# A change to a kernel

A Trainium2 kernel in raw Bass. Each change is traced through the code before it is run; then its result is given, and at the end why.

## The inputs

From the reference program:

~~~python
D_MODEL = 1024
BATCH = 1
SEQ = 128
DEPTH = 2
DEC_BATCH = 1
DEC_SEQ = 1024
PAST_LEN = 128
GRID_W = 64
HEAD_DIM = 64
H_ATTN = 6
KV_ATTN = 2
H_MLSTM = 4
H_NBHD = 6
D_FF = 4 * D_MODEL
Q_BLOCK = 128
MLSTM_CHUNK = 64
NA_ROWS = 8
NA_COLS = 16
ROPE_THETA = 10000.0
EPS = 1e-6
N_MOD = 6
W_ATTN = H_ATTN * HEAD_DIM
W_KV = KV_ATTN * HEAD_DIM
W_MLSTM = H_MLSTM * HEAD_DIM
W_NBHD = H_NBHD * HEAD_DIM
MIX_WIDTH = W_ATTN + W_MLSTM + W_NBHD
N_GATES = 4 * H_MLSTM
IN_SPLITS = (W_ATTN, W_KV, W_KV, W_MLSTM, W_MLSTM, W_MLSTM, W_MLSTM, N_GATES, W_NBHD, W_NBHD, W_NBHD)
IN_WIDTH = sum(IN_SPLITS)
kernel_name = "hybrid_diffusion_gqa_mlstm_natten_step"
~~~

The reference program's inputs, by name, type and shape:

~~~text
x_prompt: float32 [1, 128, 1024]
x_sample: float32 [1, 1024, 1024]
c: float32 [1, 1024]
cache_k_attn: float32 [1, 2, 128, 2, 64]
cache_v_attn: float32 [1, 2, 128, 2, 64]
cache_k_nbhd: float32 [1, 2, 128, 6, 64]
cache_v_nbhd: float32 [1, 2, 128, 6, 64]
state_mlstm_C: float32 [1, 2, 2, 4, 64, 64]
state_mlstm_n: float32 [1, 2, 2, 4, 64]
state_mlstm_m: float32 [1, 2, 2, 4]
c_ctx: float32 [1024]
w_ada: float32 [2, 1024, 6144]
b_ada: float32 [2, 6144]
g_pre_mix: float32 [2, 1024]
g_post_mix: float32 [2, 1024]
g_pre_ffn: float32 [2, 1024]
g_post_ffn: float32 [2, 1024]
w_in: float32 [2, 1024, 2832]
q_norm_attn: float32 [2, 64]
k_norm_attn: float32 [2, 64]
mlstm_gate_bias: float32 [2, 16]
mlstm_out_norm: float32 [2, 4, 64]
nbhd_rel_bias: float32 [2, 6, 15, 31]
w_out: float32 [2, 1024, 1024]
w_ffn_up: float32 [2, 1024, 4096]
w_ffn_down: float32 [2, 4096, 1024]
~~~

## The kernel

This version passes the check below. Parts that the changes do not touch are left out, as marked.

~~~python
from contextlib import ExitStack
import concourse.bass as bass
import concourse.mybir as mybir
import numpy as np
ALU = mybir.AluOpType
ACT = mybir.ActivationFunctionType
AX = mybir.AxisListType
F32 = mybir.dt.float32
F32R = mybir.dt.float32r
P = 128
D = 1024
KD = D // P
DEPTH = 2
LAT = 8
NT = LAT + 1
PROMPT = LAT
TOK = NT * P
CTX_SLOT = 8
PROMPT_SLOT = 9
NSLOT = 10
HD = 64
# ... lines 22 to 29 left out
OFF_A, OFF_B, OFF_C = 0, 640, 1680
# ... lines 31 to 33 left out
VA = HD + 1
# ... lines 35 to 37 left out
BIAS_U = 18
BIAS_DR = 20
BIAS_W = 2 * GRID_W - 1
# ... lines 41 to 44 left out
def key_slot(t):
    return PROMPT_SLOT if t == PROMPT else t
def shape_constants():
    f = np.float32
    ident = np.eye(P, dtype=f)
# ... lines 50 to 87 left out
        self.eng, self.sem, self.n = eng, sem, 0
# ... lines 89 to 92 left out
def build(nc, I, O):
    sems = {}
    with ExitStack() as ctx:
        sem_stack = ExitStack()
        dve_step = act_step = pool_step = None
        def sem(name):
            if name not in sems:
                sems[name] = sem_stack.enter_context(nc.semaphore(name))
            return sems[name]
        def open_section():
            nonlocal dve_step, act_step, pool_step
            dve_step = Steps(nc.vector, sem("dve_steps"))
            act_step = Steps(nc.scalar, sem("act_steps"))
# ... lines 106 to 115 left out
        def sb(name, shape, stack=ctx, dtype=F32):
            return stack.enter_context(nc.sbuf_tensor(name, shape, dtype))
        def dram(name, shape):
            return nc.dram_tensor(name, shape, F32, kind="Internal").ap()
        ps = ctx.enter_context(nc.psum_tensor("ps", [P, 8, 512], F32))
        psf = ps[:, :, :].rearrange("p b n -> p (b n)")
        x_dram = dram("x_residual", (TOK, D))
# ... lines 123 to 125 left out
        ident = sb("ident_sb", [P, P])
# ... lines 127 to 134 left out
        modT = sb("modT", [P, 4, KD, 2])
        gate = sb("gate", [P, 2, 2, D])
        mix = sb("mix", [P, NT, D])
        small = sb("small", [P, 256])
        with nc.Block() as block:
            @block.sync
            def _(sp):
# ... lines 142 to 145 left out
                sp.dma_start(x_dram[0:LAT * P, :], I["x_sample"]).then_inc(sem("residual_copied"), 16)
                sp.dma_start(x_dram[LAT * P:TOK, :], I["x_prompt"]).then_inc(sem("residual_copied"), 16)
# ... lines 148 to 154 left out
            def _(pool):
                pool.memset(ones[:, :], 1.0)
                pool.memset(small[:, :], 0.0)
                pool.memset(minus_half[:, :], -0.5)
            @block.scalar
            def _(act):
                act.dma_start(condT[:, :, :], I["condT"]).then_inc(sem("cond_loaded"), 16)
                act.wait_ge(sem("cond_loaded"), 16)
                act.activation(cond_e[:, :, :], condT[:, :, :], ACT.Exp, scale=-1.0).then_inc(sem("cond_exp"), 1)
            @block.vector
            def _(dve):
                step = Steps(dve, sem("silu_steps"))
                dve.wait_ge(sem("cond_exp"), 1)
                step(dve.tensor_scalar(cond_e[:, :, :], cond_e[:, :, :], 1.0, None, ALU.add))
                step(dve.reciprocal(cond_e[:, :, :], cond_e[:, :, :]))
                step(dve.tensor_tensor(condT[:, :, :], condT[:, :, :], cond_e[:, :, :], ALU.mult))
# ... lines 171 to 177 stand in the diff
                    sp.dma_start(ring[:, c, :, 0:n], w_in[:, :, o:o + n]).then_inc(sem("next_w_loaded"), 16)
                sp.wait_ge(sem("next_w_loaded"), 16 * len(cuts))
            def load_c_weights(sp, pair):
                for m in range(3):
# ... lines 182 to 184 left out
            class Modulation:
                CHUNK = 256
                HALVES = CHUNK // P
                def __init__(self, tag, vectors, w, own):
                    self.tag, self.w, self.ring = tag, w, w.shape[1]
                    self.chunks = [(v, q) for v in vectors for q in range(D // self.CHUNK)]
# ... lines 191 to 201 left out
                def sem(self, name):
                    return sem(f"{self.tag}_{name}")
# ... lines 204 to 282 left out
            def input_norm():
                AHEAD = 4
                with ExitStack() as own:
                    mods = Modulation("mix_mods", (0, 1), sb("w_ada_ring", [P, 4, KD, Modulation.CHUNK], own), own)
                    x = sb("in_x", [P, NT, D], own)
                    junk = sb("in_junk", [P, D], own)
                    ssq, rstd = small[:, 0:NT], small[:, NT:2 * NT]
                    def turned_to(t, k):
                        at = t % 2 * 1024 + k * P
                        return psf[:, at:at + P]
                    with nc.Block() as block:
                        @block.sync
                        def _(sp):
                            mods.load_gain(sp)
                            for t in range(NT):
                                if t == AHEAD:
                                    for c in range(mods.n):
                                        mods.load(sp, c)
                                sp.dma_start(x[:, t, :], x_dram[t * P:(t + 1) * P, :]).then_inc(sem(f"in_x_loaded{t}"), 16)
                            load_cuts(sp, A_CUTS[:1])
                        @block.tensor
                        def _(pe):
                            for c in range(mods.n):
                                mods.tensor_step(pe, c)
                            for t in range(NT):
                                pe.wait_ge(sem("in_normed"), t + 1)
                                if t >= 2:
                                    pe.wait_ge(sem("in_modulated_dve"), t - 1)
                                    pe.wait_ge(sem("in_modulated_act"), t - 1)
                                for k in range(KD):
                                    mm = pe.transpose(turned_to(t, k), x[:, t, k * P:(k + 1) * P], ident[:, :])
                                mm.then_inc(sem("in_turned"), 1)
                        @block.scalar
                        def _(act):
# ... lines 317 to 325 left out
                            for t in range(NT):
# ... lines 327 to 330 left out
                                for k in range(4, KD):
                                    a = act.activation(hT[:, k, t * P:(t + 1) * P], turned_to(t, k), ACT.Identity,
                                                       bias=modT[:, 0, k, c:c + 1], scale=modT[:, 1, k, c:c + 1])
                                a.then_inc(sem("in_modulated_act"), 1)
                        @block.gpsimd
                        def _(pool):
                            for t in range(NT):
                                pool.wait_ge(sem("in_squared"), t + 1)
                                pool_step(pool.tensor_scalar(rstd[:, t:t + 1], ssq[:, t:t + 1], 1.0 / D, EPS, ALU.mult, ALU.add))
                                pool.tensor_tensor(rstd[:, t:t + 1], rstd[:, t:t + 1], minus_half[:, 0:1], ALU.pow).then_inc(sem("in_rstd"), 1)
                        @block.vector
                        def _(dve):
                            def normalise(t):
                                dve.wait_ge(sem("in_rstd"), t + 1)
                                dve.tensor_scalar(x[:, t, :], x[:, t, :], rstd[:, t:t + 1], None, ALU.mult).then_inc(sem("in_normed"), 1)
                            for t in range(AHEAD):
                                normalise(t)
                            dve.wait_ge(mods.sem("chunk_done"), mods.n)
                            for t in range(NT):
                                c = 1 if t == PROMPT else 0
                                dve.wait_ge(sem("in_turned"), t + 1)
                                for k in range(4):
                                    a = dve.tensor_scalar(hT[:, k, t * P:(t + 1) * P], turned_to(t, k), modT[:, 1, k, c:c + 1], modT[:, 0, k, c:c + 1],
                                                          ALU.mult, ALU.add)
                                a.then_inc(sem("in_modulated_dve"), 1)
                                if t + AHEAD < NT:
# ... lines 357 to 491 stand in the diff
                P_sb = sb(f"{tag}_probs", [P, 2, NT * P], own)
                PT = sb(f"{tag}_probsT", [P, 2, NT * P], own)
                Ssb = sb(f"{tag}_scores", [P, 2, n_bias_cols], own) if n_bias_cols else None
                biased = sb(f"{tag}_bias_tiles", [P, 2, n_bias_cols], own) if n_bias_cols else None
                nmax = small[:, 64:68]
                den = small[:, 68:72]
                rden = small[:, 72:76]
# ... lines 499 to 509 left out
                turned, pv_done, out_done = sem(f"{tag}_probs_turned"), sem(f"{tag}_pv_done"), sem(f"{tag}_out_done")
# ... lines 511 to 518 left out
                def PTp(i, k, z):
                    at = (i % 2 * 3 + k // 3) * 512 + k % 3 * P
# ... lines 521 to 523 left out
                def tensor(pe):
# ... lines 525 to 531 left out
                    def turn(i):
                        pe.wait_ge(exp_done, i + 1)
                        for gi, e, n, a, b in units[i]["groups"]:
                            for k in range(a, b):
                                mm = pe.transpose(PTp(i, k, k + 1), P_sb[:, i % 2, k * P:(k + 1) * P], ident[:, :])
                            mm.then_inc(turned, 1)
# ... lines 538 to 564 left out
                def scalar(act):
                    def exp(i):
# ... lines 567 to 571 left out
                        act.activation(P_sb[:, i % 2, 0:n], src, ACT.Exp, bias=nmax[:, i % 4:i % 4 + 1],
                                       accum_out=den[:, i % 4:i % 4 + 1]).then_inc(exp_done, 1)
# ... lines 574 to 607 left out
            def mixer_a():
                with ExitStack() as own:
                    Z = sb("a_z", [P, NT, 512], own)
                    QK = sb("a_qkT", [P, 4, NSLOT * P], own)
                    V = sb("a_v", [P, NSLOT, P], own)
                    g = sb("a_g", [P, 8, HD], own)
                    ctx_k = sb("a_ctx_k", [P, P], own)
                    with ExitStack() as inner:
# ... lines 616 to 618 left out
                        zr = sb("a_zr", [P, 2, 512], inner)
# ... lines 620 to 624 left out
                        with nc.Block() as block:
                            @block.sync
                            def _(sp):
# ... lines 628 to 630 left out
                                sp.dma_start(V[:, CTX_SLOT, :], I["cache_v_attn"][l]).then_inc(sem("a_ctx_v_loaded"), 16)
# ... lines 632 to 636 left out
                                sp.wait_ge(sem("a_normed"), NT)
                                sp.dma_start(O["new_k_attn"][l], Z[:, PROMPT, 384:512]).then_inc(sem("a_cache_stored"), 16)
                                sp.wait_ge(sem("a_v_copied"), NT)
# ... lines 640 to 645 stand in the diff
                                    for t in range(NT):
                                        j = c * NT + t
                                        if j >= 4:
                                            pe.wait_ge(sem("a_projected_copied"), j - 3)
                                        for k in range(KD):
# ... lines 651 to 689 stand in the diff
                                    if t >= 1:
                                        u = t - 1
                                        pool.wait_ge(sem("a_squares_summed"), t)
                                        pool_step(pool.tensor_scalar(rs[:, u, :], ss[:, u, :], 1.0 / HD, EPS, ALU.mult, ALU.add))
                                        pool.tensor_tensor(rs[:, u, :], rs[:, u, :], minus_half[:, 0:8], ALU.pow).then_inc(sem("a_rstd"), 1)
                            @block.vector
                            def _(dve):
                                dve.wait_ge(sem("a_g_loaded"), 8 * 16)
                                dve.wait_ge(sem("a_rotary_loaded"), 32)
                                dve_step(dve.tensor_scalar(g[:, 0:6, :], g[:, 0:6, :], SCALE, None, ALU.mult))
                                def norm_and_rotate(t):
                                    z = Z[:, t, :].rearrange("p (h d) -> p h d", d=HD)
                                    dve.wait_ge(sem("a_rstd"), t + 1)
                                    dve_step(dve.tensor_tensor(z, z, rs[:, t, :].unsqueeze(2).to_broadcast([P, 8, HD]), ALU.mult))
                                    dve.tensor_tensor(z, z, g[:, :, :], ALU.mult).then_inc(sem("a_normed"), 1)
                                    dve.wait_ge(sem("a_normed"), t + 1)
                                    if t >= 2:
                                        dve.wait_ge(sem("a_qk_turned"), t - 1)
                                    outq = zr[:, t % 2, 0:384].rearrange("p (g n d) -> p n g d", n=2, d=HD)
                                    outk = zr[:, t % 2, 384:512]
                                    if t == PROMPT:
                                        dve_step(dve.tensor_copy(outq, Z[:, t, 0:384].rearrange("p (n g d) -> p n g d", n=2, d=HD)))
                                        dve.tensor_copy(outk, Z[:, t, 384:512]).then_inc(sem("a_rotated"), 1)
# ... lines 713 to 723 left out
                                    dve.tensor_tensor(outk, r1[:, t % 2, 384:512], r2[:, 384:512], ALU.add).then_inc(sem("a_rotated"), 1)
# ... lines 725 to 732 left out
                    for t in [PROMPT] + list(range(LAT)):
                        s = key_slot(t)
                        for h in range(6):
                            n = h // 3
                            rows = slice(n * HD, (n + 1) * HD)
# ... lines 738 to 751 left out
                        def _(sp):
                            load_c_weights(sp, 0)
                            sp.wait_ge(sem("a_cache_stored"), 32)
            def mixer_c(pair):
                tag = f"c{pair}"
                with ExitStack() as own:
                    QK = sb(f"{tag}_qkT", [P, 2, NSLOT * P], own)
                    V = sb(f"{tag}_v", [P, NSLOT, P], own)
# ... lines 760 to 819 left out
                        def _(dve):
                            for t in range(NT):
                                dve.wait_ge(sem(f"{tag}_v_projected"), t + 1)
                                dve.tensor_copy(V[:, key_slot(t), :], ps[:, 3 + t % 3, 0:P]).then_inc(sem(f"{tag}_v_copied"), 1)
# ... lines 824 to 845 left out
                        def _(sp):
                            if pair < 2:
                                load_c_weights(sp, pair + 1)
                            else:
                                load_cuts(sp, B_CUTS[:2])
                            sp.wait_ge(sem(f"{tag}_cache_stored"), 32)
# ... lines 852 to 863 left out
            def mixer_b():
                with ExitStack() as own:
# ... lines 866 to 897 left out
                        def _(pool):
                            pool_step(pool.memset(state[:, :, :, :], 0.0))
                            pool.sem_inc(sem("b_state_cleared"), 1)
                            pool_step(pool.memset(state_p[:, :, :, :], 0.0))
                            pool_step(pool.memset(kT[HD:P, :, 0, :], 0.0))
                            pool_step(pool.memset(kT[0:HD, :, 1, :], 0.0))
                            pool_step(pool.memset(V[:, :, :, HD:VA], 1.0))
# ... lines 905 to 1134 left out
                    with nc.Block() as block:
                        @block.tensor
                        def _(pe):
# ... lines 1138 to 1150 left out
                            def apply(i):
                                d, t, c = work[i]
                                st = state_p if t == PROMPT else state
                                tt = slice(t * P, (t + 1) * P)
                                if i >= 2:
                                    pe.wait_ge(sem("b_combined"), i - 1)
                                    pe.wait_ge(sem("b_state_new"), i - 1)
# ... lines 1158 to 1166 left out
                                    pe.wait_ge(sem("b_state_new"), i)
# ... lines 1168 to 1177 left out
                        def _(act):
                            for i, (d, t, c) in enumerate(work):
                                act.wait_ge(sem("b_masked"), i + 1)
                                for h in range(4):
                                    a = act.activation(E4[:, i % 2, h * P:(h + 1) * P], E4[:, i % 2, h * P:(h + 1) * P], ACT.Exp,
                                                       bias=cols[:, qA, d, t, h:h + 1])
# ... lines 1184 to 1191 left out
                        def _(pool):
                            for i, (d, t, c) in enumerate(work):
                                if i >= 2:
                                    pool.wait_ge(sem("b_updated"), i - 1)
                                pool.tensor_tensor(KS[:, i % 2, :].rearrange("p (h d) -> p h d", d=HD), K[:, t, :].rearrange("p (h d) -> p h d", d=HD),
                                                   cols[:, qAE, d, t, :].unsqueeze(2).to_broadcast([P, 4, HD]), ALU.mult).then_inc(sem("b_keys_scaled"), 1)
                        @block.vector
                        def _(dve):
                            def mask(i):
# ... lines 1201 to 1204 left out
                                dve.tensor_tensor(E4[:, i % 2, :].rearrange("p (h t) -> p h t", h=4), ps[:, 2, :].rearrange("p (h t) -> p h t", h=4),
                                                  causal[:, d:d + 1, :].to_broadcast([P, 4, P]), ALU.add).then_inc(sem("b_masked"), 1)
                            def weight(i):
# ... lines 1208 to 1210 left out
                                dve.tensor_tensor(W4[:, i % 2, :], ps[:, i % 2, :], E4[:, i % 2, :], ALU.mult).then_inc(sem("b_weighted"), 1)
                            def finish(i):
# ... lines 1213 to 1216 left out
                                dve.tensor_tensor(N4[:, i % 2, :], ps[:, 5 + i % 2, 0:4 * VA], J4[:, i % 2, :], ALU.add).then_inc(sem("b_combined"), 1)
                                dve.wait_ge(sem("b_updated"), i + 1)
                                st = state_p if t == PROMPT else state
                                for pr in range(2):
                                    for j in range(2):
                                        rows, cc = slice(j * HD, (j + 1) * HD), slice(j * VA, (j + 1) * VA)
                                        o = pr * 2 * VA
                                        a = dve.scalar_tensor_tensor(st[rows, d, pr, cc], st[rows, d, pr, cc], decay[rows, d, pr, c:c + 1],
                                                                     ps[rows, 7, o + j * VA:o + (j + 1) * VA], ALU.mult, ALU.add)
                                a.then_inc(sem("b_state_new"), 1)
                                dve.wait_ge(sem("b_combined"), i + 1)
                                dve_step(dve.scalar_tensor_tensor(dn, N3[:, :, HD], -1.0, N3[:, :, HD], ALU.mult, ALU.max))
                                dve_step(dve.tensor_tensor(dn, dn, cols[:, qEM, d, t, :], ALU.max))
                                dve_step(dve.reciprocal(rdn, dn))
                                dst = (HB[:, t, :] if d else mix[:, t, 384:640]).rearrange("p (h d) -> p h d", d=HD)
                                dve_step(dve.tensor_tensor(dst, N3[:, :, 0:HD], rdn.unsqueeze(2).to_broadcast([P, 4, HD]), ALU.mult))
                            mask(0)
                            for i in range(nw):
                                if i + 1 < nw:
                                    mask(i + 1)
                                weight(i)
# ... lines 1238 to 1252 stand in the diff
                        ss = small[:, 120:120 + 4 * NT].rearrange("p (t h) -> p t h", h=4)
# ... lines 1254 to 1259 stand in the diff
                        def _(act):
                            act.wait_ge(sem("b_directions_added"), 1)
                            act.activation(squares, h, ACT.Square).then_inc(sem("b_out_squared"), 1)
                        @block.gpsimd
                        def _(pool):
                            pool.wait_ge(sem("b_out_summed"), 1)
                            pool_step(pool.tensor_scalar(rs, ss, 1.0 / HD, EPS, ALU.mult, ALU.add))
                            pool_step(pool.tensor_tensor(rs, rs, minus_half[:, 0:4 * NT].rearrange("p (t h) -> p t h", h=4), ALU.pow))
                            pool.sem_inc(sem("b_out_rstd"), 1)
                        @block.vector
                        def _(dve):
                            dve.tensor_tensor(h, h, HB[:, :, :], ALU.add).then_inc(sem("b_directions_added"), 1)
                            dve.wait_ge(sem("b_out_squared"), 1)
                            dve.tensor_reduce(ss, squares.rearrange("p t (h d) -> p t h d", d=HD), AX.X, ALU.add).then_inc(sem("b_out_summed"), 1)
                            dve_step(dve.tensor_tensor(h, h, OG[:, :, 0:256], ALU.mult))
                            dve.wait_ge(sem("b_out_rstd"), 1)
                            for t in range(NT):
                                dve.tensor_tensor(h4[:, t, :, :], h4[:, t, :, :], rs[:, t, :].unsqueeze(2).to_broadcast([P, 4, HD]), ALU.mult)
            def out_projection():
# ... lines 1279 to 1281 left out
                with ExitStack() as own:
# ... lines 1283 to 1285 left out
                    with nc.Block() as block:
                        @block.sync
                        def _(sp):
                            for c in range(NCUT):
                                if c >= 2:
                                    sp.wait_ge(sem("o_w_lo"), c - 1)
                                sp.dma_start(raw[:, c % 2, :, :], w_out[:, :, c * CUT:(c + 1) * CUT]).then_inc(sem(f"o_w_loaded{c % 2}"), 16)
                        @block.tensor
                        def _(pe):
# ... lines 1295 to 1300 left out
                            for c in range(NCUT):
                                pe.wait_ge(sem("o_w_lo"), c + 1)
                                for t in range(NT):
# ... lines 1304 to 1308 left out
                                    tt = slice(t * P, (t + 1) * P)
# ... lines 1310 to 1315 left out
                        def _(dve):
# ... lines 1317 to 1321 left out
                            for t in range(NT):
                                tt = slice(t * P, (t + 1) * P)
# ... lines 1324 to 1347 left out
            def mlp():
# ... lines 1349 to 1354 left out
                with ExitStack() as own:
                    raw_up = sb("w_up_raw", [P, KD, HID], own)
                    raw_down = sb("w_down_raw", [P, KH, D], own)
                    up_hi, up_lo = (sb(f"w_up_{x}", [P, KD, HID], own, F32R) for x in ("hi", "lo"))
                    down_hi, down_lo = (sb(f"w_down_{x}", [P, KH, D], own, F32R) for x in ("hi", "lo"))
                    u_hi, u_lo = (sb(f"u_{x}", [P, KH, TOK], own, F32R) for x in ("hi", "lo"))
                    relu = sb("relu", [P, 2, 384], own)
                    square = sb("square", [P, 2, 384], own)
                    with nc.Block() as block:
                        @block.sync
                        def _(sp):
                            for g in range(NG):
                                if g >= 1:
                                    sp.wait_ge(sem("m_up_lo"), g)
                                sp.dma_start(raw_up[:, :, :], w_up[:, :, g * HID:(g + 1) * HID]).then_inc(sem("m_up_loaded"), 16)
                                if g >= 1:
                                    sp.wait_ge(sem("m_down_lo"), g)
                                sp.dma_start(raw_down[:, :, :], w_down[g]).then_inc(sem("m_down_loaded"), 16)
                        @block.gpsimd
                        def _(pool):
                            pool.memset(mix[:, :, :], 0.0).then_inc(sem("m_out_cleared"), 1)
                            with pool.Fori(0, NG) as g:
                                pool.wait_ge(sem("m_up_hi"), g + 1)
                                pool.tensor_tensor(up_lo[:, :, :], raw_up[:, :, :], up_hi[:, :, :].bitcast(F32), ALU.subtract).then_inc(sem("m_up_lo"), 1)
                                pool.wait_ge(sem("m_down_hi"), g + 1)
                                pool.tensor_tensor(down_lo[:, :, :], raw_down[:, :, :], down_hi[:, :, :].bitcast(F32), ALU.subtract).then_inc(sem("m_down_lo"), 1)
# ... lines 1381 to 1407 left out
                        def _(act):
                            with act.Fori(0, NG) as g:
# ... lines 1410 to 1415 left out
                                for j in range(UP):
# ... lines 1417 to 1424 left out
                                    act.copy(u_hi[:, m, n * 384:(n + 1) * 384], square[:, j % 2, :]).then_inc(sem("m_u_hi"), 1)
                        @block.vector
                        def _(dve):
                            dve.wait_ge(sem("m_out_cleared"), 1)
                            with dve.Fori(0, NG) as g:
                                for j in range(UP):
                                    n, m = j // KH, j % KH
                                    dve.wait_ge(sem("m_u_hi"), g * UP + j + 1)
                                    dve.tensor_tensor(u_lo[:, m, n * 384:(n + 1) * 384], square[:, j % 2, :],
                                                      u_hi[:, m, n * 384:(n + 1) * 384].bitcast(F32), ALU.subtract).then_inc(sem("m_u_lo"), 1)
                                for j in range(DOWN):
# ... lines 1436 to 1438 left out
                                    dve.tensor_tensor(y, y, ps[:, 3 + j % 5, :], ALU.add).then_inc(sem("m_added"), 1)
            open_section()
            mixer_memory = ExitStack()
            hT = sb("hT", [P, KD, TOK], mixer_memory)
# ... lines 1443 to 1453 left out
            mixer_memory.close()
            mlp_memory = ExitStack()
            hi = sb("h_hi", [P, KD, TOK], mlp_memory, F32R)
# ... lines 1457 to 1466 stand in the diff
            def _(sp):
                sp.dma_start(O["y_sample"], x_dram[0:LAT * P, :]).then_inc(sem("outputs_stored"), 16)
                sp.dma_start(O["y_prompt"], x_dram[LAT * P:TOK, :]).then_inc(sem("outputs_stored"), 16)
                sp.wait_ge(sem("outputs_stored"), 32)
        sem_stack.close()
OUTS = (
    ("y_prompt", (P, D), (1, P, D)),
    ("y_sample", (LAT * P, D), (1, LAT * P, D)),
# ... lines 1475 to 1519 left out
~~~

## The check

Each version is built for the chip and then run in the instruction-level simulator with its race detector on. The run must end, and the outputs must be finite and agree with the reference within bounds. A version can fail by a data race, a semaphore race, a deadlock, NaN or inf, wrong values, a read of memory that it has not written, or a refusal by the build. The simulator fills memory that was never written with NaN and refuses most reads of bytes that still belong to an earlier tile.

## Change 1, to the kernel above

~~~diff
--- before.py
+++ after.py
@@ -171,7 +171,7 @@
         close_section()
         with nc.Fori(0, DEPTH) as l:
             w_in = I["w_in"][l].rearrange("(k p) n -> p k n", p=P)
-            A_CUTS = ((OFF_A, 384), (OFF_A + 384, 256))
+            A_CUTS = ((OFF_A + 384, 256), (OFF_A, 384))
             B_CUTS = ((OFF_B, 256), (OFF_B + 768, 272), (OFF_B + 256, 256), (OFF_B + 512, 256))
             def load_cuts(sp, cuts):
                 for c, (o, n) in enumerate(cuts):
@@ -357,135 +357,120 @@
                                     normalise(t + AHEAD)
             def residual_norm(tag, sub, norm):
                 with ExitStack() as own:
-                    xt = sb(f"{tag}_x_tiles", [P, 3, D], own)
-                    junk = sb(f"{tag}_norm_junk", [P, D], own)
-                    xn = sb(f"{tag}_x_normed", [P, 2, D], own)
-                    full = sb(f"{tag}_h_full", [P, 2, KD, P], own) if norm == 1 else None
-                    hi_done, lo_done = sem(f"{tag}_hi_done"), sem(f"{tag}_lo_done")
-                    def modulated(t, k):
-                        return full[:, t % 2, k, :] if norm == 1 else hT[:, k, t * P:(t + 1) * P]
-                    ssq = small[:, 0:NT]
-                    rstd = small[:, NT:2 * NT]
-                    ssq2 = small[:, 2 * NT:3 * NT]
-                    rstd2 = small[:, 3 * NT:4 * NT]
-                    loaded = [sem(f"{tag}_x_loaded{i}") for i in range(3)]
-                    stored = [sem(f"{tag}_x_stored{i}") for i in range(3)]
-                    y_sq, y_rstd = sem(f"{tag}_y_squares"), sem(f"{tag}_y_rstd")
-                    x_new, x_sq, x_rstd = sem(f"{tag}_x_new"), sem(f"{tag}_x_squares"), sem(f"{tag}_x_rstd")
-                    normed, turned = sem(f"{tag}_normed"), sem(f"{tag}_turned")
-                    mod_d, mod_a = sem(f"{tag}_modulated_dve"), sem(f"{tag}_modulated_act")
+                    x = sb(f"{tag}_x", [P, NT, D], own)
+                    junk = sb(f"{tag}_junk", [P, D], own)
+                    xn = sb(f"{tag}_x_normed", [P, 2, D], own) if norm else None
+                    FULL = 3
+                    full = sb(f"{tag}_h_full", [P, FULL, KD, P], own) if norm else None
+                    ssq, rstd = small[:, 0:NT], small[:, NT:2 * NT]
+                    ssq2, rstd2 = small[:, 2 * NT:3 * NT], small[:, 3 * NT:4 * NT]
+                    y_sq, y_rstd, x_new = sem(f"{tag}_y_squares"), sem(f"{tag}_y_rstd"), sem(f"{tag}_x_new")
+                    if norm:
+                        x_sq, x_rstd = sem(f"{tag}_x_squares"), sem(f"{tag}_x_rstd")
+                        normed, turned = sem(f"{tag}_normed"), sem(f"{tag}_turned")
+                        mod_d, mod_a = sem(f"{tag}_modulated_dve"), sem(f"{tag}_modulated_act")
+                        hi_done, lo_done = sem(f"{tag}_hi_done"), sem(f"{tag}_lo_done")
+                    ON_DVE = 3
+                    ADD, SQUARES, NORM, MODULATE, HIGH, LOW = 1, 2, 3, 4, 5, 6
+                    STEPS = NT + (LOW if norm else ADD)
+                    def turned_to(t, k, z):
+                        return psf[:, t % 2 * 1024 + k * P:t % 2 * 1024 + z * P]
                     with nc.Block() as block:
                         @block.sync
                         def _(sp):
-                            for t in range(NT + 2):
-                                if t < NT:
-                                    if t >= 3:
-                                        if sub is not None:
-                                            sp.wait_ge(stored[t % 3], 16 * (t // 3))
-                                        if norm is not None:
-                                            sp.wait_ge(normed, t - 2)
-                                    sp.dma_start(xt[:, t % 3, :], x_dram[t * P:(t + 1) * P, :]).then_inc(loaded[t % 3], 16)
-                                if sub is not None and t >= 2:
-                                    u = t - 2
-                                    sp.wait_ge(x_new, u + 1)
-                                    sp.dma_start(x_dram[u * P:(u + 1) * P, :], xt[:, u % 3, :]).then_inc(stored[u % 3], 16)
-                            if sub is not None:
-                                for i in range(3):
-                                    sp.wait_ge(stored[i], 16 * 3)
+                            for t in range(NT):
+                                sp.dma_start(x[:, t, :], x_dram[t * P:(t + 1) * P, :]).then_inc(sem(f"{tag}_x_loaded{t}"), 16)
+                            for t in range(NT):
+                                sp.wait_ge(x_new, t + 1)
+                                sp.dma_start(x_dram[t * P:(t + 1) * P, :], x[:, t, :]).then_inc(sem(f"{tag}_x_stored"), 16)
+                            sp.wait_ge(sem(f"{tag}_x_stored"), 16 * NT)
                         @block.scalar
                         def _(act):
                             def squares_y(t):
                                 act_step(act.activation(junk[:, :], mix[:, t, :], ACT.Square, accum_out=ssq[:, t:t + 1]))
                                 act.sem_inc(y_sq, 1)
                             def squares_x(t):
-                                if sub is None:
-                                    act.wait_ge(loaded[t % 3], 16 * (t // 3 + 1))
-                                else:
-                                    act.wait_ge(x_new, t + 1)
-                                act_step(act.activation(junk[:, :], xt[:, t % 3, :], ACT.Square, accum_out=ssq2[:, t:t + 1]))
+                                act.wait_ge(x_new, t + 1)
+                                act_step(act.activation(junk[:, :], x[:, t, :], ACT.Square, accum_out=ssq2[:, t:t + 1]))
                                 act.sem_inc(x_sq, 1)
                             def modulate(t):
                                 c = 1 if t == PROMPT else 0
                                 act.wait_ge(turned, t + 1)
-                                if norm == 1 and t >= 2:
-                                    act.wait_ge(lo_done, t - 1)
-                                for k in range(4, KD):
-                                    a = act.activation(modulated(t, k), psf[:, t % 2 * 1024 + k * P:t % 2 * 1024 + (k + 1) * P],
-                                                       ACT.Identity, bias=modT[:, 2 * norm, k, c:c + 1],
-                                                       scale=modT[:, 2 * norm + 1, k, c:c + 1])
+                                if t >= FULL:
+                                    act.wait_ge(lo_done, t - FULL + 1)
+                                for k in range(ON_DVE, KD):
+                                    a = act.activation(full[:, t % FULL, k, :], turned_to(t, k, k + 1), ACT.Identity,
+                                                       bias=modT[:, 2, k, c:c + 1], scale=modT[:, 3, k, c:c + 1])
                                 a.then_inc(mod_a, 1)
-                                if norm == 1:
-                                    act.wait_ge(mod_a, t + 1)
-                                    act.wait_ge(mod_d, t + 1)
-                                    act.copy(hi[:, :, t * P:(t + 1) * P], full[:, t % 2, :, :]).then_inc(hi_done, 1)
-                            for t in range(NT + 2):
-                                if sub is not None and t < NT:
-                                    squares_y(t)
-                                if norm is not None and 1 <= t <= NT:
-                                    squares_x(t - 1)
-                                if norm is not None and t >= 2:
-                                    modulate(t - 2)
+                            def high_part(t):
+                                act.wait_ge(mod_a, t + 1)
+                                act.wait_ge(mod_d, t + 1)
+                                act.copy(hi[:, :, t * P:(t + 1) * P], full[:, t % FULL, :, :]).then_inc(hi_done, 1)
+                            for n in range(STEPS):
+                                if n < NT:
+                                    squares_y(n)
+                                if norm and 0 <= n - HIGH < NT:
+                                    high_part(n - HIGH)
+                                if norm and 0 <= n - SQUARES < NT:
+                                    squares_x(n - SQUARES)
+                                if norm and 0 <= n - MODULATE < NT:
+                                    modulate(n - MODULATE)
                         @block.gpsimd
                         def _(pool):
                             def inverse_root(s, r, t, ready, done):
                                 pool.wait_ge(ready, t + 1)
                                 pool_step(pool.tensor_scalar(r[:, t:t + 1], s[:, t:t + 1], 1.0 / D, EPS, ALU.mult, ALU.add))
                                 pool.tensor_tensor(r[:, t:t + 1], r[:, t:t + 1], minus_half[:, 0:1], ALU.pow).then_inc(done, 1)
-                            for t in range(NT + 1):
-                                if sub is not None and t < NT:
-                                    inverse_root(ssq, rstd, t, y_sq, y_rstd)
-                                if norm is not None and t >= 1:
-                                    inverse_root(ssq2, rstd2, t - 1, x_sq, x_rstd)
+                            for n in range(NT + SQUARES):
+                                if n < NT:
+                                    inverse_root(ssq, rstd, n, y_sq, y_rstd)
+                                if norm and n >= SQUARES:
+                                    inverse_root(ssq2, rstd2, n - SQUARES, x_sq, x_rstd)
                         @block.vector
                         def _(dve):
                             def add_residual(t):
                                 dve.wait_ge(y_rstd, t + 1)
-                                dve.wait_ge(loaded[t % 3], 16 * (t // 3 + 1))
                                 dve_step(dve.scalar_tensor_tensor(mix[:, t, :], mix[:, t, :], rstd[:, t:t + 1],
                                                                   gate[:, sub, 1 if t == PROMPT else 0, :], ALU.mult, ALU.mult))
-                                dve.tensor_tensor(xt[:, t % 3, :], xt[:, t % 3, :], mix[:, t, :], ALU.add).then_inc(x_new, 1)
+                                dve.wait_ge(sem(f"{tag}_x_loaded{t}"), 16)
+                                dve.tensor_tensor(x[:, t, :], x[:, t, :], mix[:, t, :], ALU.add).then_inc(x_new, 1)
                             def normalise(t):
                                 dve.wait_ge(x_rstd, t + 1)
-                                if sub is not None:
-                                    dve.wait_ge(x_new, t + 1)
+                                dve.wait_ge(x_new, t + 1)
                                 if t >= 2:
                                     dve.wait_ge(turned, t - 1)
-                                dve.tensor_scalar(xn[:, t % 2, :], xt[:, t % 3, :], rstd2[:, t:t + 1], None, ALU.mult).then_inc(normed, 1)
+                                dve.tensor_scalar(xn[:, t % 2, :], x[:, t, :], rstd2[:, t:t + 1], None, ALU.mult).then_inc(normed, 1)
                             def modulate(t):
                                 c = 1 if t == PROMPT else 0
                                 dve.wait_ge(turned, t + 1)
-                                if norm == 1 and t >= 2:
-                                    dve.wait_ge(lo_done, t - 1)
-                                for k in range(4):
-                                    a = dve.tensor_scalar(modulated(t, k), psf[:, t % 2 * 1024 + k * P:t % 2 * 1024 + (k + 1) * P],
-                                                          modT[:, 2 * norm + 1, k, c:c + 1], modT[:, 2 * norm, k, c:c + 1],
-                                                          ALU.mult, ALU.add)
+                                if t >= FULL:
+                                    dve.wait_ge(lo_done, t - FULL + 1)
+                                for k in range(ON_DVE):
+                                    a = dve.tensor_scalar(full[:, t % FULL, k, :], turned_to(t, k, k + 1), modT[:, 3, k, c:c + 1],
+                                                          modT[:, 2, k, c:c + 1], ALU.mult, ALU.add)
                                 a.then_inc(mod_d, 1)
                             def low_part(t):
                                 dve.wait_ge(hi_done, t + 1)
                                 tt = slice(t * P, (t + 1) * P)
-                                dve.tensor_tensor(lo[:, :, tt], full[:, t % 2, :, :], hi[:, :, tt].bitcast(F32), ALU.subtract).then_inc(lo_done, 1)
-                            for t in range(NT + 3):
-                                if sub is not None and t < NT:
-                                    add_residual(t)
-                                if norm is not None and 1 <= t <= NT:
-                                    normalise(t - 1)
-                                if norm == 1 and t >= 3:
-                                    low_part(t - 3)
-                                if norm is not None and 2 <= t < NT + 2:
-                                    modulate(t - 2)
+                                dve.tensor_tensor(lo[:, :, tt], full[:, t % FULL, :, :], hi[:, :, tt].bitcast(F32), ALU.subtract).then_inc(lo_done, 1)
+                            for n in range(ADD, STEPS):
+                                if n - ADD < NT:
+                                    add_residual(n - ADD)
+                                if norm and 0 <= n - LOW < NT:
+                                    low_part(n - LOW)
+                                if norm and 0 <= n - NORM < NT:
+                                    normalise(n - NORM)
+                                if norm and 0 <= n - MODULATE < NT:
+                                    modulate(n - MODULATE)
                         @block.tensor
                         def _(pe):
-                            if norm is None:
-                                return
-                            for t in range(NT):
+                            for t in range(NT if norm else 0):
                                 pe.wait_ge(normed, t + 1)
                                 if t >= 2:
                                     pe.wait_ge(mod_d, t - 1)
                                     pe.wait_ge(mod_a, t - 1)
                                 for k in range(KD):
-                                    mm = pe.transpose(psf[:, t % 2 * 1024 + k * P:t % 2 * 1024 + (k + 1) * P],
-                                                      xn[:, t % 2, k * P:(k + 1) * P], ident[:, :])
+                                    mm = pe.transpose(turned_to(t, k, k + 1), xn[:, t % 2, k * P:(k + 1) * P], ident[:, :])
                                 mm.then_inc(turned, 1)
             def attention(tag, units, own, n_bias_cols):
                 nu = len(units)
@@ -640,6 +625,14 @@
                                 sp.dma_start(O["new_v_attn"][l], V[:, PROMPT_SLOT, :]).then_inc(sem("a_cache_stored"), 16)
                             @block.tensor
                             def _(pe):
+                                def turn(t):
+                                    pe.wait_ge(sem("a_rotated"), t + 1)
+                                    if t >= 2:
+                                        pe.wait_ge(sem("a_qk_copied"), t - 1)
+                                    for m in range(4):
+                                        mm = pe.transpose(ps[:, 4 + t % 2, m * P:(m + 1) * P], zr[:, t % 2, m * P:(m + 1) * P], ident[:, :])
+                                    mm.then_inc(sem("a_qk_turned"), 1)
+                                LAG = 3
                                 for c, (o, n) in enumerate(cuts):
                                     if c == 1:
                                         pe.wait_ge(sem("a_w_loaded1"), 16)
@@ -651,39 +644,37 @@
                                             mm = pe.matmul(ps[:, j % 4, 0:n], hT[:, k, t * P:(t + 1) * P], ring[:, c, k, 0:n],
                                                            start=(k == 0), stop=(k == KD - 1))
                                         mm.then_inc(sem("a_projected"), 1)
+                                        if c == 1 and t >= LAG:
+                                            turn(t - LAG)
                                 pe.wait_ge(sem("a_ctx_k_loaded"), 16)
                                 pe.transpose(ps[:, 6, 0:P], ctx_k[:, :], ident[:, :]).then_inc(sem("a_ctx_turned"), 1)
-                                for t in range(NT):
-                                    pe.wait_ge(sem("a_rotated"), t + 1)
-                                    if t >= 2:
-                                        pe.wait_ge(sem("a_qk_copied"), t - 1)
-                                    for m in range(4):
-                                        mm = pe.transpose(ps[:, 4 + t % 2, m * P:(m + 1) * P], zr[:, t % 2, m * P:(m + 1) * P], ident[:, :])
-                                    mm.then_inc(sem("a_qk_turned"), 1)
+                                for t in range(NT - LAG, NT):
+                                    turn(t)
                             @block.scalar
                             def _(act):
+                                def take_turned(t):
+                                    act.wait_ge(sem("a_qk_turned"), t + 1)
+                                    act.copy(QK[:, :, key_slot(t) * P:(key_slot(t) + 1) * P],
+                                             ps[:, 4 + t % 2, :].rearrange("p (m n) -> p m n", m=4)).then_inc(sem("a_qk_copied"), 1)
                                 for j in range(2 * NT):
                                     t = j % NT
                                     act.wait_ge(sem("a_projected"), j + 1)
                                     if j < NT:
+                                        act.copy(V[:, key_slot(t), :], ps[:, j % 4, P:2 * P]).then_inc(sem("a_v_copied"), 1)
+                                        act.copy(Z[:, t, 384:512], ps[:, j % 4, 0:P]).then_inc(sem("a_projected_copied"), 1)
+                                    else:
                                         act.copy(Z[:, t, 0:384], ps[:, j % 4, 0:384]).then_inc(sem("a_projected_copied"), 1)
-                                    else:
-                                        act.copy(Z[:, t, 384:512], ps[:, j % 4, 0:P]).then_inc(sem("a_k_copied"), 1)
-                                        act.copy(V[:, key_slot(t), :], ps[:, j % 4, P:2 * P]).then_inc(sem("a_v_copied"), 1)
-                                        act.wait_ge(sem("a_v_copied"), t + 1)
-                                        act.wait_ge(sem("a_k_copied"), t + 1)
-                                        act.sem_inc(sem("a_projected_copied"), 1)
+                                        if t >= 4:
+                                            take_turned(t - 4)
                                 act.wait_ge(sem("a_ctx_turned"), 1)
                                 act.copy(QK[:, 3, CTX_SLOT * P:(CTX_SLOT + 1) * P], ps[:, 6, 0:P])
-                                for t in range(NT):
-                                    act.wait_ge(sem("a_qk_turned"), t + 1)
-                                    act.copy(QK[:, :, key_slot(t) * P:(key_slot(t) + 1) * P],
-                                             ps[:, 4 + t % 2, :].rearrange("p (m n) -> p m n", m=4)).then_inc(sem("a_qk_copied"), 1)
+                                for t in range(NT - 4, NT):
+                                    take_turned(t)
                             @block.gpsimd
                             def _(pool):
                                 for t in range(NT + 1):
                                     if t < NT:
-                                        pool.wait_ge(sem("a_k_copied"), t + 1)
+                                        pool.wait_ge(sem("a_projected_copied"), NT + t + 1)
                                         if t >= 2:
                                             pool.wait_ge(sem("a_squares_summed"), t - 1)
                                         pool.tensor_tensor(sq[:, t % 2, :], Z[:, t, :], Z[:, t, :], ALU.mult).then_inc(sem("a_squared"), 1)
@@ -1238,15 +1229,6 @@
                                 if i >= 1:
                                     finish(i - 1)
                             finish(nw - 1)
-                        @block.sync
-                        def _(sp):
-                            sp.wait_ge(sem("b_state_new"), len(work))
-                            for d in range(2):
-                                for h in range(4):
-                                    pr, j = h // 2, h % 2
-                                    rows = slice(j * HD, (j + 1) * HD)
-                                    sp.dma_start(O["new_C"][l, d, h], state_p[rows, d, pr, j * VA:j * VA + HD]).then_inc(sem("b_state_stored"), 16)
-                                    sp.dma_start(O["new_n"][l, d, h], state_p[rows, d, pr, j * VA + HD:(j + 1) * VA]).then_inc(sem("b_state_stored"), 16)
                     with nc.Block() as block:
                         h = mix[:, :, 384:640]
                         h4 = h.rearrange("p t (h d) -> p t h d", d=HD)
@@ -1254,6 +1236,12 @@
                         rs = small[:, 160:160 + 4 * NT].rearrange("p (t h) -> p t h", h=4)
                         @block.sync
                         def _(sp):
+                            for d in range(2):
+                                for h in range(4):
+                                    pr, j = h // 2, h % 2
+                                    rows = slice(j * HD, (j + 1) * HD)
+                                    sp.dma_start(O["new_C"][l, d, h], state_p[rows, d, pr, j * VA:j * VA + HD]).then_inc(sem("b_state_stored"), 16)
+                                    sp.dma_start(O["new_n"][l, d, h], state_p[rows, d, pr, j * VA + HD:(j + 1) * VA]).then_inc(sem("b_state_stored"), 16)
                             sp.wait_ge(sem("b_state_stored"), 16 * 16)
                         squares = hflat[:, 0:NT * 256].rearrange("p (t d) -> p t d", d=256)
                         @block.scalar
@@ -1457,10 +1445,10 @@
             lo = sb("h_lo", [P, KD, TOK], mlp_memory, F32R)
             open_section()
             out_projection()
-            residual_norm("mix", 0, 1)
+            residual_norm("mix", 0, True)
             mlp()
             mlp_memory.close()
-            residual_norm("mlp", 1, None)
+            residual_norm("mlp", 1, False)
             close_section()
         with nc.Block() as block:
             @block.sync
~~~

### Trace

1. Hunks in diff order.
   - `A_CUTS` is swapped: `ring[:, 0]` now holds the 256 K/V columns and `ring[:, 1]` the 384 Q columns.
   - `residual_norm`: `x` becomes nine resident tiles, with one load semaphore per tile and a single `x_stored`. `full` has 3 slots, `ON_DVE = 3` sets the column split, and the pipeline gets new stages. PSUM banks 0-3.
   - `mixer_a` tensor: `turn(t)` is interleaved at `LAG = 3`. Banks 0-3 hold projections, 4-5 turned tiles, 6 the context.
   - `mixer_a` scalar: V and K are copied first, then Q; `take_turned` is interleaved; `a_k_copied` is gone. Pool waits `a_projected_copied >= NT + t + 1`.
   - `mixer_b`: the 16 state stores move to the next block.
   - The calls pass `True` and `False`.

2. Cuts. `load_cuts(sp, A_CUTS[:1])` loads the 256 K/V columns into slot 0. The load of slot 1 is left out. In pass c=0 ACT takes `ps[:, j % 4, P:2 * P]` to V and `0:P` to `Z[:, t, 384:512]`; in c=1 it takes 0:384 to `Z[:, t, 0:384]`. Columns agree with K then V from offset 384, as the old copies had it.

3. Bank reuse in the projections. At j=4 PE waits `a_projected_copied >= 1`, so bank 0's user j=0 has been copied. For j < 9 the V copy comes first and only the Z copy raises that semaphore. Could PE overwrite V's source? The Trainium skill gives ScalarE a strict FIFO queue, but issue order alone is not completion. The passing `input_norm` already lets the last of several activations release PSUM to PE, so this idiom is not new, and no distinct failure is shown. Last trip, j=17: the wait is 14, releasing j=13 in the same bank 1.

4. Could the interleaving deadlock?
   - PE at c=1, t=3 runs `turn(0)`, needing `a_rotated >= 1`. Pool's rstd for tile 0 follows its square of tile 1, needing count 11, that is j=10, projected at t=1. The DVE driver loop is left out, but tile 0's inputs exist by then.
   - ACT at t=4 runs `take_turned(0)`, satisfied by PE's trip t=3.
   - PE at t=5 runs `turn(2)`, needing `a_qk_copied >= 1`, met by ACT's trip t=4.
   - PE at t=8 runs `turn(5)`, needing 4: tiles 0 to 3, taken on ACT's trips 4 to 7.
   - PE then turns the context, and runs `turn(6)` needing 5. ACT's trip 8 took tile 4.
   - ACT takes tiles 5 to 8 after the context; `turn(7)` needs tile 5 and `turn(8)` tile 6.
   Every wait points backward on the printed lines.

5. Squares. `pool.tensor_tensor(sq..., Z[:, t, :], Z[:, t, :])` reads both halves. Count 10 for t=0 means nine K copies and the first Q copy. Count 18 for t=8 means all 18. The removed `a_k_copied` wait is covered by this larger count.

6. State stores. The old wait `b_state_new >= len(work)` is removed. The stores start in a later Block, after the one whose `finish(nw - 1)` makes the last write. `mixer_b` already hands `h` and `HB` across that boundary with no wait in front of the later Block's first read. Two directions by four heads by two stores give 16 DMAs, matching `16 * 16`.

7. Stage order in `residual_norm`.
   - ACT at n=1 waits `x_new >= 1`. DVE's first trip n=1 adds tile 0 after `y_rstd >= 1`, from ACT n=0 and Pool n=0.
   - Middle, n=7: DVE runs add 6, low 1, normalise 4, modulate 3. ACT runs `high_part(2)`, `squares_x(6)`, `modulate(3)`. `low_part(1)` needs `hi_done >= 2`, from ACT n=6. `modulate(3)` needs `lo_done >= 1`, from DVE n=6.
   - Last: STEPS is 15, n=14, `low_part(8)`; ACT's `high_part(8)` is at n=13.
   - With `norm` False, STEPS is 10 and adds 0 to 8 all run.
   No cycle appears.

8. Slots and DMA. `full[:, 0]` is rewritten at t=3 after `lo_done >= 1`, and that low part followed `hi_done`. `xn` has two slots; `normalise(2)` waits `turned >= 1`. Each tile's load has its own semaphore, and its store waits `x_new`, which follows the load. `x_stored` is waited only at its full 144, so partial counts cannot satisfy it.

9. Space. `x` is 36 KiB, `junk` 4, `xn` 8, `full` 12: 60 KiB against 32 before. `hi` and `lo` add 72, `mix` 36, `gate` 16, making 184 KiB. Several small tensors are left out, so the total cannot be formed against roughly 208 KiB.

10. PSUM in `residual_norm`. `turned_to` gives column `t % 2 * 1024 + k * P`. For t=0, k=0..3 occupy columns 0-511, bank 0, and k=4..7 occupy bank 1. The old split was `range(4)` on DVE and `range(4, KD)` on ACT, one bank each. Now DVE runs `range(ON_DVE)`, k=0,1,2 in bank 0, and ACT runs `range(ON_DVE, KD)`, starting with k=3 at columns 384-511, also bank 0. Does a wait separate them? ACT has `act.wait_ge(turned, t + 1)` and `lo_done`; DVE has the same two. Neither waits on the other's `mod_d` or `mod_a` before reading; `high_part` waits on both only afterwards. Both are released by one `turned` increment, and ACT's first read is the one in the shared bank.

11. Does a read pair matter? The columns are disjoint and nothing is written, so the bytes do not race. The Trainium skill's PSUM page says that two different engines on one bank and quadrant collide, ScalarE-read with VectorE-read included, even at disjoint columns. All 128 partitions are read, so every quadrant is shared. For t=1 it is bank 2, for t=8 bank 0 again. `input_norm` retains the bank-aligned split at 4.

12. Weighing. The interleaving, slots, moved stores and counts close. Space remains unformed. The finding is the unordered ACT and DVE access to bank 0 at t=0 in `residual_norm("mix", 0, True)`, both released by `turned`. The forecast is a PSUM bank conflict; the remaining doubt is whether two reads are reported when they do not overlap in time.

Verdict before the run: it fails with a data race (chance of passing: 33 in 100).

### Result

The version failed with a data race.

~~~text
PsumBankConflict: PSUM bank conflict (core 0): Activation READ(ps) and the earlier DVE READ(ps) both use PSUM bank 0, partitions 0-31, and nothing orders them: the earlier instruction is DVE instruction #1002 and engine Activation is only synchronized with DVE instructions through #996.
Prior Instruction I-10620 : DVE TensorScalarPtr out=[dt.float32@mix_h_full_set+256:[[3072, 128], [1, 128]]] in=[dt.float32@ps_set+256:[[4096, 128], [1, 128]], dt.float32@modT_set+52:[[64, 128], [1, 1]], dt.float32@modT_set+36:[[64, 128], [1, 1]]] op0=AluOpType.mult reverse0=False op1=AluOpType.add reverse1=False apply_transpose=False is_tensor_scalar_addr=False is_scalar_tensor_tensor=False is_tensor_tensor_scan=False negate_second_output=False  update:S[mix_modulated_dve]++1
Current Instruction I-10393 : ACT Activation wait:S[mix_turned]>=1 out=[dt.float32@mix_h_full_set+384:[[3072, 128], [1, 128]]] in=[dt.float32@ps_set+384:[[4096, 128], [1, 128]], dt.float32@modT_set+38:[[64, 128], [1, 1]], dt.float32@modT_set+54:[[64, 128], [1, 1]], 0] func=ActivationFunctionType.Identity 
~~~

## Trying a fix

Steps 10 and 11 found it: DVE #1002 reads `ps_set+256` (k=2), Activation `ps_set+384` (k=3), both in bank 0, after only `mix_turned`. `ON_DVE = 3` is the fault; 4 gives each engine its own bank.

~~~diff
--- before.py
+++ after.py
@@ -371,5 +371,5 @@
                         mod_d, mod_a = sem(f"{tag}_modulated_dve"), sem(f"{tag}_modulated_act")
                         hi_done, lo_done = sem(f"{tag}_hi_done"), sem(f"{tag}_lo_done")
-                    ON_DVE = 3
+                    ON_DVE = 4
                     ADD, SQUARES, NORM, MODULATE, HIGH, LOW = 1, 2, 3, 4, 5, 6
                     STEPS = NT + (LOW if norm else ADD)
~~~

With 4, DVE reads k=0..3 in banks 0 or 2 and ACT reads k=4..7 in banks 1 or 3, so no tile shares a bank. Counts, semaphores and space are unchanged, and `full` is still written for all eight k. The stages after `modulate` have not been shown clean by the run, nor has the second `residual_norm`; their waits close on the printed lines, so a hidden second fault is the smaller risk. Chance of passing: 91 in 100.

The patched version passed the check.

The patch cures the fault: it adds no wait and moves the split back to the bank boundary. It gives up the uneven division, so DVE again takes four blocks and ACT four. The run shows both `residual_norm` calls clean in the simulator, but the split exists only in the first: the second passes `False` and modulates nothing. It was not run on a chip. The forecast's "no tile shares a bank" is false as worded: tiles 0 and 2 both use banks 0 and 1. It is the two engines that share none.

## Why change 1 failed

The rule comes from the PSUM page of the Trainium skill, and the check enforces it: two different engines may not use one bank and one 32-partition quadrant unordered, reads against reads included. A bank holds 512 columns, which is four blocks of 128.

The earlier kernel had the same packed layout and no wait between the two readers either. What protected it was `range(4)` against `range(4, KD)`, which placed the split on the bank boundary.

A chip would be harmed where the reads overlap: the page measured `PSUM_COLLISION` and mostly wrong data for ScalarE-read with VectorE-read, disjoint columns included. This kernel on a chip: not run.

The trace in hindsight. Step 10 decided it, and step 11 supplied the read-against-read rule; both hold. The recounts hold too: 60 KiB against 32, 184 KiB in the partial sum, counts 10 and 18, STEPS 15 and 10. Step 7 is false in two places. `SQUARES` is 2, so ACT runs `squares_x(0)`, with its wait for `x_new >= 1`, at n=2 and not at n=1, and at n=7 it runs `squares_x(5)`, not `squares_x(6)`. Its conclusion is unchanged, since `squares_x(t)` comes one trip after `add_residual(t)`. Step 6 leans on a weak precedent: on the printed lines `h` and `HB` are both written and next read by DVE, which does not show the order between DVE and a DMA that another engine starts. Step 2 left the slot 1 load unseen, step 4 the DVE driver loop, and step 9 could not form the total. The result settles step 12's doubt: unordered reads are reported. The patched version, which keeps the interleaving, moved stores and larger buffers, passed the check, so those doubts close for the simulator.

To carry over. When a change moves the point at which two engines divide a PSUM result, recompute the bank of each block on both sides; if both engines land in one bank and quadrant, look for a wait between them, even when both only read.
